# A change to a kernel

A Trainium2 kernel in Tile. Each change is traced through the code before it is run; then its result is given, and at the end why.

## The inputs

From the reference program:

~~~python
D_MODEL = 1024
BATCH = 1
SEQ = 512
DEPTH = 2
DEC_BATCH = 8
DEC_SEQ = 8
PAST_LEN = 4096
PAGE_SIZE = 128
N_MIXERS = 4
ALPHA = (2 * DEPTH) ** 0.25
BETA = (8 * DEPTH) ** -0.25
LN_EPS = 1e-5
RMS_EPS = 1e-5
S5_WIDTH = D_MODEL
S5_GROUP = 16
S5_GROUPS = S5_WIDTH // S5_GROUP
S5_STATE = 64
POOL_WIDTH = D_MODEL
POOL_WINDOWS = (2, 4, 8, 16)
POOL_GROUP = POOL_WIDTH // len(POOL_WINDOWS)
POOL_BUF = max(POOL_WINDOWS) - 1
CMLP_WIDTH = D_MODEL
CMLP_CHUNK = 128
CMLP_HEADS = 4
CMLP_HEAD_DIM = CMLP_WIDTH // CMLP_HEADS
SSD_INNER = 2 * D_MODEL
SSD_HEAD_DIM = 64
SSD_HEADS = SSD_INNER // SSD_HEAD_DIM
SSD_STATE = 128
SSD_GROUPS = 4
SSD_CONV = 4
SSD_CHUNK = 128
SSD_CONV_DIM = SSD_INNER + 2 * SSD_GROUPS * SSD_STATE
SSD_PROJ = SSD_INNER + SSD_CONV_DIM + SSD_HEADS
PEER_HEADS = 8
PEER_NKEYS = 128
PEER_EXPERTS = PEER_NKEYS * PEER_NKEYS
PEER_TOPK = 16
PEER_QDIM = 256
PEER_HALF = PEER_QDIM // 2
PEER_BLOCK = 128
kernel_name = 'hybrid_s5_pool_gmlp_ssd_peer_step'
~~~

The reference program's inputs, by name, type and shape:

~~~text
x_prompt: float32 [1, 512, 1024]
x_sample: float32 [8, 8, 1024]
state_s5_re: float32 [8, 64, 64]
state_s5_im: float32 [8, 64, 64]
state_pool: float32 [8, 15, 1024]
state_ssd_conv: float32 [8, 3, 3072]
state_ssd: float32 [8, 32, 64, 128]
s5_w_in: float32 [1024, 1024]
s5_a_re: float32 [64, 64]
s5_a_im: float32 [64, 64]
s5_log_dt: float32 [64]
s5_b_re: float32 [64, 64, 16]
s5_b_im: float32 [64, 64, 16]
s5_c_re: float32 [64, 16, 64]
s5_c_im: float32 [64, 16, 64]
s5_d: float32 [1024]
s5_w_glu: float32 [1024, 1024]
s5_b_glu: float32 [1024]
s5_w_out: float32 [1024, 1024]
pool_w_in: float32 [1024, 1024]
pool_w_grp: float32 [4, 256, 256]
pool_scale: float32 [1024]
pool_w_out: float32 [1024, 1024]
cmlp_w_in: float32 [1024, 2048]
cmlp_b_in: float32 [2048]
cmlp_ln_g: float32 [1024]
cmlp_ln_b: float32 [1024]
cmlp_w_s: float32 [4, 128, 128]
cmlp_b_s: float32 [4, 128]
cmlp_w_out: float32 [1024, 1024]
ssd_w_in: float32 [1024, 5152]
ssd_conv_w: float32 [4, 3072]
ssd_conv_b: float32 [3072]
ssd_dt_bias: float32 [32]
ssd_a_log: float32 [32]
ssd_d: float32 [32]
ssd_norm_g: float32 [2048]
ssd_w_out: float32 [2048, 1024]
ln1_g: float32 [2, 1024]
ln1_b: float32 [2, 1024]
ln2_g: float32 [2, 1024]
ln2_b: float32 [2, 1024]
peer_w_q: float32 [2, 1024, 2048]
peer_keys: float32 [2, 8, 2, 128, 128]
peer_u: float32 [2, 16384, 1024]
peer_v: float32 [2, 16384, 1024]
~~~

## The kernel

This version passes the check below. Parts that the changes do not touch are left out, as marked.

~~~python
from contextlib import ExitStack
import numpy as np
import concourse.bass as bass
import concourse.tile as tile
from concourse import mybir
F32 = mybir.dt.float32
F32R = mybir.dt.float32r
F16 = mybir.dt.float16
I32 = mybir.dt.int32
U32 = mybir.dt.uint32
AF = mybir.ActivationFunctionType
OP = mybir.AluOpType
X = mybir.AxisListType.X
PSUM = bass.MemoryType.PSUM
DRAM = bass.MemoryType.DRAM
D = 1024
KD = 8
SEQ = 512
NB = 8
TS = 64
NT = SEQ + TS
NC = 72
ND = 384
NX = 640
ALPHA = float(4.0 ** 0.25)
EPS = 1e-5
MAGIC = 12582912.0
GS = 16384.0
STEP = -1.0
CR0, CR, GC, PRE = -10.0, 6.5, 2.0, 1
OFF = [0, 16, 24, 29, 33, 36, 38, 40] + list(range(42, 50))
class Weights:
    def __init__(self, k, pool, srcs):
        self.k, self.pool, self.srcs = k, pool, srcs
        self.raw, self.hl = {}, {}
        self.nl = self.nh = self.ns = self.nu = 0
    def load(self, n):
        while self.nl < min(n, len(self.srcs)):
            src, nk = self.srcs[self.nl]
            t = self.pool.tile([128, KD, 128], F32, name="wr", bufs=3)
            self.k.nc.sync.dma_start(t[:, :nk], src)
            self.raw[self.nl] = t[:, :nk]
            self.nl += 1
    def high(self, n):
        while self.nh < min(n, len(self.srcs)):
            self.load(self.nh + 1)
            nk = self.srcs[self.nh][1]
            h = self.pool.tile([128, KD, 128], F32R, name="wh", bufs=2)
            self.k.nc.scalar.activation(h[:, :nk], self.raw[self.nh], AF.Copy)
            self.hl[self.nh] = [h]
            self.nh += 1
    def split(self, n):
        self.high(n)
        while self.ns < min(n, len(self.srcs)):
            nk = self.srcs[self.ns][1]
            h, l = self.hl[self.ns][0], self.pool.tile([128, KD, 128], F32R, name="wl", bufs=2)
            self.k.nc.vector.tensor_tensor(l[:, :nk], self.raw.pop(self.ns), h[:, :nk].bitcast(F32), op=OP.subtract)
            self.hl[self.ns].append(l)
            self.ns += 1
    def next(self, ahead=1):
        self.split(self.nu + 1)
        self.load(self.nu + 3)
        w = self.hl.pop(self.nu)
        self.nu += 1
        return w
    def next_raw(self):
        if self.nh > self.nu:
            return None
        self.load(self.nu + 3)
        w = self.raw.pop(self.nu)
        self.nu += 1
        self.nh = self.ns = self.nu
        return w
    def ahead(self, low=True):
        self.high(self.nu + 1)
        if low:
            self.split(self.nu + 1)
        self.load(self.nu + 3)
class K:
    def __init__(self, tc, I, O, dbg=None):
        self.tc, self.nc, self.I, self.O, self.dbg = tc, tc.nc, I, O, dbg or {}
        self.st = {}
    def mm(self, out, lhsT, rhs, start, stop):
        self.nc.tensor.matmul(out, lhsT, rhs, start=start, stop=stop)
    def split(self, h, l, src):
        self.nc.scalar.activation(h, src, AF.Copy)
        self.nc.vector.tensor_tensor(l, src, h.bitcast(F32), op=OP.subtract)
    def pool(self, st, name, **kw):
        kw = dict(bufs=1, side="right", reuse_waits="tile") | kw
        return st.enter_context(self.tc.tile_pool(name=name, **kw))
    def ps(self):
        return self.psa.tile([128, 512], F32, name="pa")
    def psB(self):
        return self.psb.tile([128, 512], F32, name="pb")
    def run(self):
        with ExitStack() as ctx:
# ... lines 97 to 99 left out
            P = lambda name, bufs=1, **kw: ctx.enter_context(tc.tile_pool(name=name, bufs=bufs, **kw))
# ... lines 101 to 105 left out
            srcs = [(I["w_in"][m], KD) for m in range(KD)] + [(I["w_glu"][m], KD) for m in range(KD)]
            for layer in range(2):
                if layer:
                    srcs += [(I["pw_in"][m], KD) for m in range(KD)] + [(I["w_grp"][m], 2) for m in range(KD)]
                srcs += [(I["w_q"][layer, c], KD) for c in range(16)] + [(I["U"][layer, a], KD) for a in range(128)]
            self.W = Weights(self, wp, srcs)
            self.consts()
            self.pt = self.passthrough()
            for layer in range(2):
                self.s5() if layer == 0 else self.pool_mixer()
                self.peer(layer)
    def consts(self):
        nc, c = self.nc, self.const
        V, G = nc.vector, nc.gpsimd
        it = c.tile([128, 128], I32, name="it")
        G.iota(it, pattern=[[1, 128]], base=0, channel_multiplier=-1)
        self.ident = c.tile([128, 128], F32, name="ident")
        V.tensor_scalar(self.ident, it, 0.0, None, op0=OP.is_equal)
        self.fold = c.tile([128, 128], F32, name="fold")
        V.tensor_scalar(it, it, 63, None, op0=OP.bitwise_and)
        V.tensor_scalar(self.fold, it, 0.0, None, op0=OP.is_equal)
        it2 = c.tile([128, 128], I32, name="it2")
        G.iota(it2, pattern=[[1, 128]], base=0, channel_multiplier=0)
        self.iota8 = c.tile([128, 128, 8], F16, name="iota8")
        V.tensor_copy(self.iota8, it2[:, :, None].to_broadcast([128, 128, 8]))
        self.off = c.tile([128, 2, 16], F16, name="off")
        for r in range(16):
            G.memset(self.off[:, 0, r:r + 1], float(OFF[r]))
            G.memset(self.off[:, 1, r:r + 1], float(OFF[r] - (OFF[r - 1] if r else 0)))
        self.iota16 = c.tile([128, 16], F16, name="iota16")
        V.tensor_copy(self.iota16, it2[:, :16])
    def passthrough(self):
        nc, I, O = self.nc, self.I, self.O
        Q = nc.sync
        z = self.const.tile([128, 512], F32, name="zero")
# ... lines 141 to 149 left out
        yield
        for b in range(NB):
            Q.dma_start(O["ssd_s"][b].rearrange("h p n -> (h p) n"), I["state_ssd"][b].rearrange("h p n -> (h p) n"))
            yield
    def proj(self, outs, w, xh, xl, nk=KD, k0=0):
        h, l = w
        for k in range(nk):
            for i, (a, b) in enumerate(((h, xh), (h, xl), (l, xh))):
                for o, sl in outs:
                    self.mm(o, a[:, k, :], b[:, k0 + k, sl], k == 0 and i == 0, k == nk - 1 and i == 2)
    def exp_(self, out, x, p, tag):
        V = self.nc.vector
        n = x.shape[1]
        m, r, q = (p.tile([128, n], F32, name=f"{tag}{i}") for i in range(3))
        ti = p.tile([128, n], I32, name=f"{tag}i")
        yield V.tensor_scalar(r, x, 88.0, -87.0, op0=OP.min, op1=OP.max)
        yield V.tensor_scalar(m, r, 1.4426950408889634, MAGIC, op0=OP.mult, op1=OP.add)
        yield V.tensor_scalar(m, m, MAGIC, None, op0=OP.subtract)
# ... lines 168 to 175 left out
    def sincos(self, sn, cs, ang, p):
        V = self.nc.vector
        n = ang.shape[1]
        m, r, z, s, c = (p.tile([128, n], F32, name=f"sc{i}") for i in range(5))
# ... lines 180 to 198 left out
        V.tensor_scalar(cs, cs, 1.0, None, op0=OP.add)
        yield V.scalar_tensor_tensor(sn, s, 2.0, c, op0=OP.mult, op1=OP.mult)
    def s5(self):
        tc, nc, I, O = self.tc, self.nc, self.I, self.O
        V, G, A, S = nc.vector, nc.gpsimd, nc.scalar, nc.sync
# ... lines 204 to 207 left out
        small = lambda n, w: p2.tile([128, w], F32, name=n)
# ... lines 209 to 211 left out
        br = p2.tile([128, 32, 16], F32, name="br"); bi = p2.tile([128, 32, 16], F32, name="bi")
        cr = p2.tile([128, 32, 16], F32, name="cr"); ci = p2.tile([128, 32, 16], F32, name="ci")
        xH = p2.tile([128, KD, NT], F32R, name="x0H"); xL = p2.tile([128, KD, NT], F32R, name="x0L")
        xraw = {}
        def xload(k):
            xraw[k] = p2.tile([128, NT], F32, name="xraw", bufs=3)
            S.dma_start(xraw[k], I["xT0"][:, k, :])
# ... lines 219 to 222 left out
        PW = p0.tile([128, 9, 2, 32], F32, name="PW")
        npw = p0.tile([128, 9, 32], F32, name="npw")
        CL = p1.tile([128, 32, 2, 9, 16], F32, name="CL")
        BT = p1.tile([128, 32, 2, 128], F32, name="BT")
        bb = p1.tile([128, 2, 32, 16], F32, name="bb")
        U8 = p1.tile([128, 64, NC], F32, name="U8")
        tb = p2.tile([128, 32, 16], F32, name="tb"); tg = p2.tile([128, 4, 9, 16], F32, name="tg")
        PR = p2.tile([128, 32, 2, 8], F32, name="PR"); PG = p2.tile([128, 32, 2, 9], F32, name="PG")
        bc = lambda a: a[:, :, None].to_broadcast([128, a.shape[1], 16])
        def cmul(E, outr, outi, ar, ai, b_r, b_i, t):
            E.tensor_tensor(outr, ar, b_r, op=OP.mult)
            E.tensor_tensor(t, ai, b_i, op=OP.mult)
            E.tensor_tensor(outr, outr, t, op=OP.subtract)
            E.tensor_tensor(outi, ar, b_i, op=OP.mult)
            E.tensor_tensor(t, ai, b_r, op=OP.mult)
            E.tensor_tensor(outi, outi, t, op=OP.add)
        def params():
# ... lines 240 to 264 left out
            tmp = p2.tile([128, 4, 32], F32, name="ptmp")
# ... lines 266 to 296 left out
            for q in range(8):
                BL = p2.tile([128, 2, 4, 8, 16], F32, name="BL", bufs=2)
# ... lines 299 to 317 left out
        du = self.dram.tile([D, NT], F32, name="du")
        duv = du.rearrange("(g j) (s c) -> s j g c", j=16, s=8)
        for m in range(KD):
# ... lines 321 to 326 left out
            uT = p2.tile([128, NT], F32, name="uT", bufs=2)
# ... lines 328 to 334 left out
        for _ in par:
# ... lines 336 to 338 left out
        HS = p2.tile([128, 73, 2, 32], F32, name="HS")
        SS = p2.tile([128, 8, 2, 32], F32, name="SS")
        S.dma_start(HS[:, :8].rearrange("p a b c -> p (a b c)"), I["h0"])
        G.memset(HS[:, 8], 0.0)
        Y = p2.tile([128, 64, NC], F32, name="Y")
        Tb = [p2.tile([128, 16, 128], F32, name=f"T{q}") for q in range(2)]
# ... lines 345 to 356 left out
        A1 = p0.tile([128, 2, 32], F32, name="A1"); A2 = p0.tile([128, 2, 32], F32, name="A2")
# ... lines 358 to 360 left out
        HF = p2.tile([128, 9, 2, 32], F32, name="HF")
        w1 = p2.tile([128, 8, 2, 32], F32, name="w1"); w2 = p2.tile([128, 8, 2, 32], F32, name="w2")
        def step(dst, h, si, n):
            V.tensor_tensor(w1[:, :n], A1[:, None].to_broadcast([128, n, 2, 32]), h, op=OP.mult)
            for q in range(2):
                V.tensor_tensor(w2[:, :n, q, :], A2[:, q:q + 1, :].to_broadcast([128, n, 32]), h[:, :, 1 - q, :], op=OP.mult)
            V.tensor_tensor(w1[:, :n], w1[:, :n], si, op=OP.add)
            V.tensor_tensor(dst, w1[:, :n], w2[:, :n], op=OP.add)
        for q in range(8, 72):
            step(HS[:, q + 1:q + 2], HS[:, q:q + 1], HS[:, q + 1:q + 2], 1)
        for q in range(5):
            if q < 4:
                BR = p2.tile([128, 2, 8, 4, 16], F32, name="BR")
                for ri in range(2):
                    A.activation(BR[:, ri], bb[:, ri, 8 * q:8 * q + 8, None, :].to_broadcast([128, 8, 4, 16]), AF.Copy)
                KT = p2.tile([128, 8, 128], F32, name="KT", bufs=2)
# ... lines 377 to 398 left out
        dy = self.dram.tile([D, 8, NC], F32, name="dy")
# ... lines 400 to 420 left out
        for a0, n in ((0, 2), (2, 4), (6, 4), (10, 4), (14, 4)):
# ... lines 422 to 424 left out
            hT = p0.tile([32, 4, 128], F32, name="hT", bufs=2)
            A.activation(hT[:, :n, :].rearrange("p a b -> p (a b)"), o[:32, :128 * n], AF.Copy)
            for a in range(n):
                nm = "s5_re" if a % 2 == 0 else "s5_im"
                dst = O[nm + "_p"][0] if a0 == 0 else O[nm + "_s"][(a0 + a - 2) // 2]
                G.dma_start(dst.rearrange("(g r) p -> g (r p)", r=2), hT[:, a, :])
        R2.close()
        R1.close()
        per = self.ctx.enter_context(tc.tile_pool(name="per", bufs=1, reuse_waits="tile"))
        self.x = per.tile([128, 5, D], F32, name="x")
        self.xH = per.tile([128, KD, NX], F32R, name="xH")
        self.xL = per.tile([128, KD, NX], F32R, name="xL")
        dsk = p0.tile([128, KD], F32, name="dsk"); bgl = p0.tile([128, KD], F32, name="bgl")
        S.dma_start(dsk, I["s5_d"]); S.dma_start(bgl, I["s5_b_glu"])
        oH, oL = self.xH, self.xL
        pw = self.pool(R0, "s5w")
        p5 = self.pool(R2, "s5f")
        gH = p5.tile([128, KD, NT], F32R, name="gH"); gL = p5.tile([128, KD, NT], F32R, name="gL")
        gg = p5.tile([128, KD, NT], F32, name="gg")
        for m in range(KD):
            yT = p5.tile([128, 8, NC], F32, name="yT", bufs=2)
            uT = p5.tile([128, NT], F32, name="uTr", bufs=2)
# ... lines 447 to 449 left out
            A.activation(gg[:, m, :], gg[:, m, :], AF.Gelu_apprx_tanh)
            self.split(gH[:, m], gL[:, m], gg[:, m, :])
        S.dma_start(self.x, I["x0"])
        self.out_load(I["w_out"], 0, pw)
        def gate(m, o):
            s_ = p5.tile([128, 8, NC], F32, name="sg", bufs=2)
            for q in range(2):
                A.activation(s_[:, 4 * q:4 * q + 4, :].rearrange("p a b -> p (a b)"), o[q][:, :288], AF.Sigmoid, bias=bgl[:, m:m + 1])
            og = p5.tile([128, NC, 8], F32, name="og", bufs=2)
            V.tensor_tensor(og.rearrange("p c s -> p s c"), gg[:, m, :].rearrange("p (s c) -> p s c", s=8), s_, op=OP.mult)
            ogf = og.rearrange("p c s -> p (c s)")
            self.split(oH[:, m, :SEQ], oL[:, m, :SEQ], ogf[:, TS:])
            self.split(oH[:, m, SEQ:].rearrange("p (r t) -> p r t", r=2), oL[:, m, SEQ:].rearrange("p (r t) -> p r t", r=2),
                       ogf[:, None, :TS].to_broadcast([128, 2, TS]))
        last = None
        for m in range(KD):
            w = self.W.next()
            o = [self.ps(), self.ps()]
            self.proj([(o[q][:, :288], slice(288 * q, 288 * q + 288)) for q in range(2)], w, gH, gL)
            self.W.ahead()
            if last:
                gate(*last)
# ... lines 472 to 476 left out
    def out_load(self, wsrc, layer, p):
        def part(i):
            t = p.tile([128, 512], F32, name="wor", bufs=6)
            self.nc.sync.dma_start(t, wsrc[i // KD, i % KD])
            return t
        self.wo = part, [part(i) for i in range(6)], self.ln_load("ln1", layer, p)
    def out_proj(self, layer):
        nc, I = self.nc, self.I
        oH, oL = self.xH, self.xL
        st = ExitStack()
        p = self.pool(st, f"wo{layer}")
        part, parts, ln = self.wo
        hl = {}
        def sp(i):
            while len(hl) < min(i + 1, 16):
                n = len(hl)
                h = p.tile([128, 512], F32R, name=f"woh{n}")
                l = p.tile([128, 512], F32R, name=f"wol{n}")
                self.split(h, l, parts[n])
                hl[n] = (h, l)
                if len(parts) < 16:
                    parts.append(part(len(parts)))
        sp(3)
        def res(tt):
            for half in range(2):
                o = self.ps()
                for k in range(KD):
                    sp(8 * half + k + 2)
                    h, l = hl[8 * half + k]
                    a, b = oH[:, k, 128 * tt:128 * tt + 128], oL[:, k, 128 * tt:128 * tt + 128]
                    self.mm(o, a, h, k == 0, False)
                    self.mm(o, a, l, False, False)
                    self.mm(o, b, h, False, k == KD - 1)
                xs = self.x[:, tt, 512 * half:512 * half + 512]
                yield nc.vector.scalar_tensor_tensor(xs, xs, ALPHA, o, op0=OP.mult, op1=OP.add)
                yield self.stats(tt, half, p)
        self.norms(res, ln, p, lambda tt: None, True)
        if f"x1_{layer}" in self.dbg:
            nc.sync.dma_start(self.dbg[f"x1_{layer}"], self.x)
        st.close()
    def ln_load(self, name, layer, p):
        nc, I = self.nc, self.I
        gain = p.tile([128, D], F32, name="gain"); bias = p.tile([128, D], F32, name="bias")
        nc.sync.dma_start(gain, I[name + "_g"][layer:layer + 1, :].to_broadcast([128, D]))
        nc.sync.dma_start(bias, I[name + "_b"][layer:layer + 1, :].to_broadcast([128, D]))
        return gain, bias
    def stats(self, tt, half, p):
        if half == 0:
            self.st[tt] = p.tile([128, 2, 6], F32, name=f"st{tt}")
        self.nc.vector.bn_stats(self.st[tt][:, half, :], self.x[:, tt, 512 * half:512 * half + 512])
    def layer_norm(self, tt, ln, p):
        V = self.nc.vector
        x = self.x[:, tt, :]
        v = p.tile([128, 5], F32, name="rs", bufs=2)
        ve, y, t, mv = v[:, 0:1], v[:, 1:2], v[:, 2:3], v[:, 3:5]
        yield V.bn_aggr(mv, self.st.pop(tt))
        yield V.tensor_scalar(ve, mv[:, 1:2], EPS, None, op0=OP.add)
        yi = y.bitcast(I32)
        yield V.tensor_scalar(yi, ve.bitcast(I32), 1, None, op0=OP.arith_shift_right)
        yield V.tensor_scalar(yi, yi, -1, 0x5f3759df, op0=OP.mult, op1=OP.add)
        for c in (-3.0, -12.0, -768.0):
            yield V.scalar_tensor_tensor(t, y, ve, y, op0=OP.mult, op1=OP.mult)
            yield V.scalar_tensor_tensor(y, t, c, y, op0=OP.add, op1=OP.mult)
        yield V.tensor_scalar(x, x, mv[:, 0:1], y, op0=OP.subtract, op1=OP.mult)
        yield V.scalar_tensor_tensor(x, x, -1.0 / 8192, ln[0], op0=OP.mult, op1=OP.mult)
        yield V.tensor_tensor(x, x, ln[1], op=OP.add)
    def norms(self, res, ln, p, then, transposed):
        run = {}
        def rest(tt):
            yield from self.layer_norm(tt, ln, p)
            then(tt)
            if transposed:
                yield from self.transpose_x(tt)
        for _ in res(0):
            pass
        for tt in range(5):
            a, b = rest(tt), res(tt + 1) if tt < 4 else iter(())
            c = run.pop(tt - 1, iter(()))
            for i, _ in enumerate(a):
                next(b, None)
                next(c, None)
                if i == 12:
                    break
            for _ in b:
                pass
            for _ in c:
                pass
            run[tt] = a
        for _ in run[4]:
            pass
    def transpose_x(self, tt):
        cols = slice(128 * tt, 128 * tt + 128)
        q = []
        for k0 in (0, 4):
            q.append(self.psB())
            for k in range(4):
                self.nc.tensor.transpose(q[-1][:, 128 * k:128 * k + 128], self.x[:, tt, 128 * (k0 + k):128 * (k0 + k) + 128], self.ident)
            self.nc.scalar.activation(self.xH[:, k0:k0 + 4, cols], q[-1].rearrange("p (k t) -> p k t", k=4), AF.Copy)
        yield
        for k0, o in zip((0, 4), q):
            h = self.xH[:, k0:k0 + 4, cols]
            yield self.nc.vector.tensor_tensor(self.xL[:, k0:k0 + 4, cols], o.rearrange("p (k t) -> p k t", k=4), h.bitcast(F32), op=OP.subtract)
    def pool_mixer(self):
        tc, nc, I, O = self.tc, self.nc, self.I, self.O
        V, G, A, S = nc.vector, nc.gpsimd, nc.scalar, nc.sync
        st, st2 = ExitStack(), ExitStack()
        po_ = self.pool(st, "pmo")
        oH, oL = self.xH, self.xL
        sc = po_.tile([128, KD], F32, name="sc")
        S.dma_start(sc, I["pool_scale"])
        p = self.pool(st2, "pm")
        cp = p.tile([128, KD, 16 + SEQ], F32, name="cp")
        cs = p.tile([128, KD, NB, 24], F32, name="cs")
        sp = p.tile([128, KD, NB, 15], F32, name="sp")
        S.dma_start(sp, I["pool_st"])
        S.dma_start(O["pool_s"][:, 0:7, :], I["state_pool"][:, 8:15, :])
        G.memset(cp[:, :, :16], 0.0)
        G.memset(cs[:, :, :, 0:1], 0.0)
        G.tensor_copy(cs[:, :, :, 1:16], sp)
        ci = p.tile([128, 16], I32, name="ci")
        cf = p.tile([128, 16], F32, name="cf")
        rc = p.tile([128, 4, 16], F32, name="rc")
        G.iota(ci, pattern=[[1, 16]], base=1, channel_multiplier=0)
        V.tensor_copy(cf, ci)
        for g in range(4):
            V.tensor_scalar(rc[:, g, :], cf, float(2 << g), None, op0=OP.min)
        V.reciprocal(rc, rc)
        pH = p.tile([128, KD, NT], F32R, name="pH"); pL = p.tile([128, KD, NT], F32R, name="pL")
        def windows(g):
            ms = slice(2 * g, 2 * g + 2)
            for buf, n, dst0 in ((cp, SEQ, 0), (cs, 8, SEQ)):
                sh = [128, 2, 16 + SEQ] if buf is cp else [128, 2, NB, 24]
                src, cut = buf[:, ms], lambda t, a, b: t[:, :, a:b] if buf is cp else t[:, :, :, a:b]
                cur = src
                for j in range(g + 1):
                    d = 1 << j
                    lo = 16 - ((2 << g) - (2 << j))
                    nx = p.tile(sh, F32, name=f"win{dst0}", bufs=2)
                    V.tensor_tensor(cut(nx, lo, 16 + n), cut(cur, lo, 16 + n), cut(cur, lo - d, 16 + n - d), op=OP.add)
                    cur = nx
                po = p.tile([128, 2, n] if buf is cp else [128, 2, NB, n], F32, name=f"po{dst0}", bufs=2)
                V.scalar_tensor_tensor(po, cut(cur, 16, 16 + n), 1.0 / (2 << g), cut(src, 16, 16 + n), op0=OP.mult, op1=OP.subtract)
                if buf is cp:
                    t = p.tile([128, 2, 16], F32, name="po16", bufs=2)
                    V.tensor_tensor(t, cur[:, :, 16:32], rc[:, g:g + 1, :].to_broadcast([128, 2, 16]), op=OP.mult)
                    V.tensor_tensor(po[:, :, :16], t, src[:, :, 16:32], op=OP.subtract)
                else:
                    po = po.rearrange("p m b t -> p m (b t)")
                w_ = n if buf is cp else TS
                self.split(pH[:, ms, dst0:dst0 + w_], pL[:, ms, dst0:dst0 + w_], po)
        for m in range(KD):
            w = self.W.next()
            o = [self.ps(), self.ps()]
            self.proj([(o[0], slice(0, SEQ)), (o[1][:, :TS], slice(SEQ, NT))], w, self.xH, self.xL)
            self.W.ahead()
            A.activation(cp[:, m, 16:], o[0], AF.Copy)
            A.activation(cs[:, m, :, 16:], o[1][:, :TS].rearrange("p (b t) -> p b t", b=NB), AF.Copy)
            if m % 2:
                windows(m // 2)
        def rows():
            for sample, n in ((False, 16), (True, TS)):
                row = p.tile([TS, D], F32, name="row", bufs=2)
                for h in range(2):
                    o = self.ps()
                    for a in range(4):
                        m = 4 * h + a
                        t = cp[:, m, SEQ:]
                        if sample:
                            t = p.tile([128, TS], F32, name="rt", bufs=2)
                            G.tensor_copy(t.rearrange("p (b t) -> p b t", b=NB), cs[:, m, :, 16:])
                        nc.tensor.transpose(o[:n, 128 * a:128 * a + 128], t, self.ident)
                    A.activation(row[:n, 512 * h:512 * h + 512], o[:n, :], AF.Copy)
                if not sample:
                    S.dma_start(O["pool_p"][0], row[1:16, :])
                else:
                    for b in range(NB):
                        S.dma_start(O["pool_s"][b, 7:15, :], row[8 * b:8 * b + 8, :])
        self.out_load(I["pw_out"], 1, po_)
        for m in range(KD):
            if m == 6:
                rows()
            w = self.W.next()
            o = [self.ps(), self.ps()]
            self.proj([(o[0], slice(0, SEQ)), (o[1][:, :TS], slice(SEQ, NT))], w, pH, pL, nk=2, k0=2 * (m // 2))
            self.W.ahead()
            s_ = sc[:, m:m + 1]
            A.activation(oH[:, m, :SEQ], o[0], AF.Copy, scale=s_)
            V.scalar_tensor_tensor(oL[:, m, :SEQ], o[0], s_, oH[:, m, :SEQ].bitcast(F32), op0=OP.mult, op1=OP.subtract)
            o2 = o[1][:, None, :TS].to_broadcast([128, 2, TS])
            h2, l2 = (t[:, m, SEQ:].rearrange("p (r t) -> p r t", r=2) for t in (oH, oL))
            A.activation(h2, o2, AF.Copy, scale=s_)
            V.scalar_tensor_tensor(l2, o2, s_, h2.bitcast(F32), op0=OP.mult, op1=OP.subtract)
        st2.close()
        self.out_proj(1)
        st.close()
    def peer(self, layer):
        tc, nc, I = self.tc, self.nc, self.I
        V, G, A, S = nc.vector, nc.gpsimd, nc.scalar, nc.sync
        st, rt, rk, rq, ct = (ExitStack() for _ in range(5))
        pg = self.pool(st, "pg")
        gidx = pg.tile([128, 2, 128], I32, name="gidx")
        ggate = pg.tile([128, 2, 128], F32, name="ggate")
        acc = pg.tile([128, 2, D], F32, name="acc")
        gs = self.gather(layer, pg, gidx, ggate, acc)
        GD = self.dram.tile([12, 128, 128, 32], F32, name=f"GD{layer}")
        SD = self.dram.tile([128, 128, ND], F32, name=f"SD{layer}")
        pv = self.pool(st, "pv")
        p2 = self.pool(rt, "pr2")
        xT = p2.tile([128, KD, ND], F32, name="xT")
        G.tensor_tensor(xT, self.xH[:, :, :ND].bitcast(F32), self.xL[:, :, :ND].bitcast(F32), op=OP.add)
        pr = self.pool(rk, "pr")
        tv = pr.tile([128, 5, 16, 16], F32, name="tv")
        ti = pr.tile([128, 5, 16, 16], U32, name="ti")
        pq = self.pool(rq, "pq")
        kraw, khl = {}, {}
        def kload(q):
            kraw[q] = pq.tile([128, 4, 128], F32, name="kraw", bufs=2)
            S.dma_start(kraw[q], I["keysT"][layer][:, 4 * q:4 * q + 4])
        def ksplit(q):
            h = pq.tile([128, 4, 128], F32R, name="kH", bufs=2); l = pq.tile([128, 4, 128], F32R, name="kL", bufs=2)
            self.split(h, l, kraw[q])
            khl[q] = (h, l)
        kload(0)
        kload(1)
        def scores(c, qH, qL):
            o = [self.psB(), self.psB()]
            kH, kL = khl[c // 4]
            sc = pq.tile([128, 5, 128], F32, name="sc", bufs=3)
            for tt in range(5):
                ts = slice(128 * tt, 128 * tt + 128)
                d = o[tt // 4][:, 128 * (tt % 4):128 * (tt % 4) + 128]
                self.mm(d, qH[:, ts], kH[:, c % 4, :], True, False)
                self.mm(d, qH[:, ts], kL[:, c % 4, :], False, False)
                self.mm(d, qL[:, ts], kH[:, c % 4, :], False, True)
            A.activation(sc[:, :4].rearrange("p a b -> p (a b)"), o[0], AF.Copy)
            A.activation(sc[:, 4], o[1][:, :128], AF.Copy)
            return sc
        def tops(c, sc):
            self.top16([(sc[:, tt], tv[:, tt, c], ti[:, tt, c]) for tt in range(5)])
        prev = prev2 = None
        for c in range(16):
            w = self.W.next()
            o = [self.ps(), self.ps()]
            self.proj([(o[q][:, :320], slice(320 * q, 320 * q + 320)) for q in range(2)], w, self.xH, self.xL)
            self.W.ahead()
            if c % 4 == 0:
                ksplit(c // 4)
                if c // 4 + 2 < 4:
                    kload(c // 4 + 2)
            if layer == 0:
                next(self.pt, None)
            if prev:
                s_ = (c - 1, scores(c - 1, *prev))
            qH = pq.tile([128, NX], F32R, name="qH", bufs=2); qL = pq.tile([128, NX], F32R, name="qL", bufs=2)
            for q in range(2):
                self.split(qH[:, 320 * q:320 * q + 320], qL[:, 320 * q:320 * q + 320], o[q][:, :320])
            if prev2:
                tops(*prev2)
            prev2 = s_ if prev else None
            prev = (qH, qL)
        s_ = (15, scores(15, *prev))
        tops(*prev2)
        tops(*s_)
        rq.close()
        bg = self.routing(tv, ti, p2, rk, gidx, ggate, GD)
        self.gready = False
        pulled, nsteps = 0, 384
        credit, gcredit, done = CR0, 0.0, False
        NP, last = 0, None
        def spill():
            n, o = last
            g = p2.tile([128, ND], F32, name="g", bufs=3)
            A.activation(g, o[:, :ND], AF.Gelu_apprx_tanh)
            A.dma_start(SD[n], g)
        while not done:
            credit += CR
            o = self.psB()
            w = self.W.next_raw()
            if w is None:
                self.proj([(o[:, :ND], slice(0, ND))], self.W.next(), self.xH, self.xL)
            else:
                for k in range(KD):
                    self.mm(o[:, :ND], w[:, k, :], xT[:, k, :], k == 0, k == KD - 1)
            if last:
                spill()
# ... lines 762 to 765 left out
            while gcredit >= 1:
                next(gs, None)
                gcredit -= 1
                credit -= 1.25
                pulled += 1
            while credit > 0 and not done:
                c = next(bg, None)
                if c is None:
                    done = True
                elif c == STEP:
                    break
                else:
                    credit -= c
        self.W.ahead()
        spill()
        before = pulled
        rt.close()
        pe = self.pool(ct, "pe")
        ab = [self.ps() for _ in range(6)]
        NA = 4
        Gt = {}
        spilled = list(range(NP))
        fresh = list(range(NP, 128))
        nf = len(fresh)
        i = j = 0
        seq = []
        while i < len(spilled) or j < nf:
            if j < nf and (i >= len(spilled) or j * len(spilled) <= i * nf):
                seq.append(("f", fresh[j])); j += 1
            else:
                seq.append(("s", spilled[i])); i += 1
        vraw, sraw, vhl = {}, {}, {}
        def gtile(kind, a):
            key = (kind, a // NA)
            if key not in Gt:
                t = pe.tile([128, 12, NA, 32], F32, name="Gt" + kind, bufs=2)
                a0 = a // NA * NA
                S.dma_start(t.rearrange("p k a t -> p k (a t)"), GD[:, :, a0:a0 + NA, :].rearrange("k b a t -> b k (a t)"))
                Gt[key] = t
            return Gt[key][:, :, a % NA, :]
        def vload(n):
            if n < 128 and n not in vraw:
                kind, a = seq[n]
                t = pv.tile([128, D], F32, name="vr", bufs=3)
                S.dma_start(t, I[f"peer_v{layer}"][128 * a:128 * a + 128, :])
                vraw[n] = t
                if kind == "s":
                    g = pe.tile([128, ND], F32, name="gs", bufs=3)
                    S.dma_start(g, SD[a])
                    sraw[a] = g
                gtile(kind, a)
        def vsplit(n):
            if n < 128 and n not in vhl:
                h = pe.tile([128, D], F32R, name="vh", bufs=2)
                l = pe.tile([128, D], F32R, name="vl", bufs=2)
                self.split(h, l, vraw[n])
                vhl[n] = (h, l)
        def sstep():
            w = self.W.next()
            o = self.psB()
            self.proj([(o[:, :ND], slice(0, ND))], w, self.xH, self.xL)
            self.W.ahead()
            g = pe.tile([128, ND], F32, name="g", bufs=PRE + 1)
            A.activation(g, o[:, :ND], AF.Gelu_apprx_tanh)
            return g
        def weights(n, g):
            kind, a = seq[n]
            k12 = lambda t: t.rearrange("p (k t) -> p k t", k=12)
            V.tensor_tensor(k12(g), k12(g), gtile(kind, a), op=OP.mult)
            wh = pe.tile([128, ND], F32R, name="wwh", bufs=2); wl = pe.tile([128, ND], F32R, name="wwl", bufs=2)
            self.split(wh, wl, g)
            return wh, wl
        def vprod(n, w):
            wh, wl = w
            h, l = vhl.pop(n)
            for tt in range(3):
                ts = slice(128 * tt, 128 * tt + 128)
                for i, (a, b) in enumerate(((wh, h), (wh, l), (wl, h))):
                    for q in range(2):
                        self.mm(ab[2 * tt + q], a[:, ts], b[:, 512 * q:512 * q + 512], n == 0 and i == 0, n == 127 and i == 2)
        for n in range(3):
            vload(n)
# ... lines 848 to 851 left out
        for n in fn[:PRE]:
            fr[n] = sstep()
        wt = weights(0, fr.pop(0) if seq[0][0] == "f" else sraw.pop(seq[0][1]))
        for n in range(128):
            vload(n + 3)
            vsplit(n + 1)
            if nxt < len(fn) and fn[nxt - PRE + 1] <= n + 2:
                fr[fn[nxt]] = sstep()
                nxt += 1
            vprod(n, wt)
            if n + 1 < 128:
                kind, a = seq[n + 1]
                wt = weights(n + 1, fr.pop(n + 1) if kind == "f" else sraw.pop(a))
            while pulled < before + (nsteps - before) * (n + 1) / 128:
                next(gs, None)
                pulled += 1
        for _ in gs:
            pass
        ln = self.ln_load("ln2", layer, pe)
        def ffn(tt):
            for h in range(2):
                xs = self.x[:, tt, 512 * h:512 * h + 512]
                if tt < 3:
                    o = ab[2 * tt + h]
                elif tt == 3:
                    o = acc[:, 0, 512 * h:512 * h + 512]
                else:
                    o = self.psB()
                    self.mm(o, self.fold, acc[:, 1, 512 * h:512 * h + 512], True, True)
                yield V.scalar_tensor_tensor(xs, xs, ALPHA, o, op0=OP.mult, op1=OP.add)
                yield self.stats(tt, h, pe)
        self.norms(ffn, ln, pe, lambda tt: None if layer == 0 else S.dma_start(self.O["y"][:, tt], self.x[:, tt]), layer == 0)
        if f"x2_{layer}" in self.dbg:
            S.dma_start(self.dbg[f"x2_{layer}"], self.x)
        ct.close()
        st.close()
    def top16(self, sets):
        V = self.nc.vector
        for s, v, i in sets:
            V.max(v[:, 0:8], s)
        for s, v, i in sets:
            V.max_index(i[:, 0:8], v[:, 0:8], s)
        for s, v, i in sets:
            V.match_replace(s, v[:, 0:8], s, -3.0e38)
        for s, v, i in sets:
            V.max(v[:, 8:16], s)
        for s, v, i in sets:
            V.max_index(i[:, 8:16], v[:, 8:16], s)
    def routing(self, tv, ti, p, rk, gidx, ggate, GD):
        nc = self.nc
        V, A, S = nc.vector, nc.scalar, nc.sync
        i1T = p.tile([128, ND], F16, name="i1T"); i2T = p.tile([128, ND], F16, name="i2T")
        gH = p.tile([128, ND], F16, name="gH"); gL = p.tile([128, ND], F16, name="gL")
        st = ExitStack()
        p2 = self.pool(st, "st2")
        r = {}
        for u in range(2):
            yield from self.stage2(tv[:, 3 + u:4 + u], ti[:, 3 + u:4 + u], 1, p2, r)
            f = p2.tile([128, 128], F32, name="idf")
            V.scalar_tensor_tensor(f, r["i1"][:, 0], 128.0, r["i2"][:, 0], op0=OP.mult, op1=OP.add)
            if u == 0:
                V.tensor_copy(gidx[:, 0], f)
                V.tensor_copy(ggate[:, 0], r["gate"][:, 0])
            else:
                for q in range(2):
                    rows = slice(64 * q, 64 * q + 64)
                    V.tensor_copy(gidx[rows, 1, :64], f[rows, rows])
                    V.tensor_copy(ggate[rows, 1, :64], r["gate"][rows, 0, rows])
            self.gready = True
            yield 0.8
        for tt in range(3):
            yield from self.stage2(tv[:, tt:tt + 1], ti[:, tt:tt + 1], 1, p2, r)
            yield STEP
            o = self.ps()
            for a, t in enumerate((r["i1"], r["i2"], r["gate"])):
                nc.tensor.transpose(o[:, 128 * a:128 * a + 128], t[:, 0], self.ident)
            ts = slice(128 * tt, 128 * tt + 128)
            A.activation(i1T[:, ts], o[:, 0:128], AF.Copy)
            A.activation(i2T[:, ts], o[:, 128:256], AF.Copy)
            A.activation(gH[:, ts], o[:, 256:384], AF.Copy, scale=GS)
            V.scalar_tensor_tensor(gL[:, ts], o[:, 256:384], GS, gH[:, ts], op0=OP.mult, op1=OP.subtract)
        st.close()
        rk.close()
        yield STEP
        sh = [128, 128, 8]
        stg = None
        ph = self.pool(st, "hots")
        def hots(i):
            ts = slice(8 * i, 8 * i + 8)
            bcs = lambda t: t[:, None, ts].to_broadcast(sh)
            Bm = ph.tile(sh, F16, name="Bm", bufs=2); Am = ph.tile(sh, F16, name="Am", bufs=1)
            AH = ph.tile(sh, F16, name="AH", bufs=2); AL = ph.tile(sh, F16, name="AL", bufs=2)
            V.tensor_tensor(Bm, self.iota8, bcs(i2T), op=OP.is_equal)
            V.tensor_tensor(Am, self.iota8, bcs(i1T), op=OP.is_equal)
            V.tensor_tensor(AH, Am, bcs(gH), op=OP.mult)
            V.tensor_tensor(AL, Am, bcs(gL), op=OP.mult)
            return Bm, AH, AL
        prev = None
        for i in range(49):
            new = hots(i) if i < 48 else None
            if i:
                if (i - 1) % 4 == 0:
                    stg = ph.tile([128, 128, 32], F32, name="stg", bufs=2)
                Bm, AH, AL = prev
                for t4 in range(2):
                    o = self.ps()
                    for t in range(4):
                        d = o[:, 128 * t:128 * t + 128]
                        self.mm(d, Bm[:, :, 4 * t4 + t], AH[:, :, 4 * t4 + t], True, False)
                        self.mm(d, Bm[:, :, 4 * t4 + t], AL[:, :, 4 * t4 + t], False, True)
                    t0 = 8 * ((i - 1) % 4) + 4 * t4
                    A.activation(stg[:, :, t0:t0 + 4].rearrange("p a t -> p t a"), o.rearrange("p (t a) -> p t a", t=4), AF.Copy, scale=1.0 / GS)
                if i % 4 == 0:
                    S.dma_start(GD[i // 4 - 1], stg)
            prev = new
            yield 2.4
        st.close()
    def stage2(self, tv, ti, nt, p, out):
        nc = self.nc
        V, A = nc.vector, nc.scalar
        n8 = 8 * nt
        T = lambda n, w, dt=F32: p.tile([128, 8, w], dt, name=n)[:, :n8]
        v = tv.rearrange("p t (h s) k -> p (t h) s k", s=2)
        ids = p.tile([128, 8, 2, 16], F16, name="ids")[:, :n8]
# ... lines 976 to 994 left out
        rep, hot, prod = (p.tile([128, 8, 16, 16], F16, name=k)[:, :n8] for k in ("rep", "hot", "prod"))
        def total(t, o):
            n = 16
            while n > 2:
                n //= 2
                V.tensor_tensor(t[:, :, :, :n], t[:, :, :, :n], t[:, :, :, n:2 * n], op=OP.add)
                yield 0.6 * nt * n / 8
            V.tensor_tensor(o, t[:, :, :, 0], t[:, :, :, 1], op=OP.add)
# ... lines 1003 to 1017 left out
        V.tensor_tensor(gt, gt, sm.to_broadcast([128, n8, 16]), op=OP.mult)
# ... lines 1019 to 1028 left out
    def gather(self, layer, p, gidx, ggate, acc):
        nc, I = self.nc, self.I
        V, A = nc.vector, nc.scalar
        act = p.tile([128, 2, 128], F32, name="gact")
        def rows(table, u, j):
            t = p.tile([128, D], F32, name="grow", bufs=6)
            nc.gpsimd.indirect_dma_start(out=t, out_offset=None, in_=table,
                                         in_offset=bass.IndirectOffsetOnAxis(ap=gidx[:, u, j:j + 1], axis=0))
            return t
# ... lines 1038 to 1054 left out
def prep(inputs):
    a = {k: np.asarray(v) for k, v in inputs.items()}
    C = np.ascontiguousarray
    X = np.concatenate([a["x_prompt"][0], a["x_sample"].reshape(TS, D)], 0)
# ... lines 1059 to 1088 left out
OUTS = {
# ... lines 1090 to 1093 left out
def kernel(**inputs):
# ... lines 1095 to 1098 left out
    I = {n: nc.dram_tensor("in_" + n, v.shape, mybir.dt.from_np(v.dtype), kind="ExternalInput").ap() for n, v in arrays.items()}
    O = {n: nc.dram_tensor("out_" + n, v, F32, kind="ExternalOutput").ap() for n, v in OUTS.items()}
# ... lines 1101 to 1108 left out
~~~

## The check

Each version is built for the chip and then run in the instruction-level simulator with its race detector on. The run must end, and the outputs must be finite and agree with the reference within bounds. A version can fail by a data race, a semaphore race, a deadlock, NaN or inf, wrong values, a read of memory that it has not written, or a refusal by the build. The simulator fills memory that was never written with NaN and refuses most reads of bytes that still belong to an earlier tile. Tile gives a tile its slot at its first write; tiles of one tag take their slots in the order in which the code first writes them, while other ready work may be reordered; a deadlock over slots is found when the kernel is built.

## Change 1, to the kernel above

~~~diff
--- before.py
+++ after.py
@@ -79,7 +79,7 @@
 class K:
     def __init__(self, tc, I, O, dbg=None):
         self.tc, self.nc, self.I, self.O, self.dbg = tc, tc.nc, I, O, dbg or {}
-        self.st = {}
+        self.st, self.pre = {}, []
     def mm(self, out, lhsT, rhs, start, stop):
         self.nc.tensor.matmul(out, lhsT, rhs, start=start, stop=stop)
     def split(self, h, l, src):
@@ -510,7 +510,7 @@
                 xs = self.x[:, tt, 512 * half:512 * half + 512]
                 yield nc.vector.scalar_tensor_tensor(xs, xs, ALPHA, o, op0=OP.mult, op1=OP.add)
                 yield self.stats(tt, half, p)
-        self.norms(res, ln, p, lambda tt: None, True)
+        self.norms(res, ln, p, lambda tt: None, True, False)
         if f"x1_{layer}" in self.dbg:
             nc.sync.dma_start(self.dbg[f"x1_{layer}"], self.x)
         st.close()
@@ -540,7 +540,23 @@
         yield V.tensor_scalar(x, x, mv[:, 0:1], y, op0=OP.subtract, op1=OP.mult)
         yield V.scalar_tensor_tensor(x, x, -1.0 / 8192, ln[0], op0=OP.mult, op1=OP.mult)
         yield V.tensor_tensor(x, x, ln[1], op=OP.add)
-    def norms(self, res, ln, p, then, transposed):
+    def early(self):
+        w, o = self.W.next(), self.ps()
+        self.proj([(o[:, :ND], slice(0, ND))], w, self.xH, self.xL)
+        self.pre.append((w, o))
+        if len(self.pre) == 1:
+            self.W.ahead()
+    def projected(self, n):
+        if self.pre:
+            w, o = self.pre.pop(0)
+            outs = [(self.ps()[:, :NT - ND], slice(ND, NT))]
+            self.proj(outs, w, self.xH, self.xL)
+            outs.insert(0, (o[:, :ND], slice(0, ND)))
+        else:
+            outs = [(self.ps()[:, :b - a], slice(a, b)) for a, b in ((0, n), (n, NT))]
+            self.proj(outs, self.W.next(), self.xH, self.xL)
+        return outs
+    def norms(self, res, ln, p, then, transposed, beside):
         run = {}
         def rest(tt):
             yield from self.layer_norm(tt, ln, p)
@@ -553,14 +569,18 @@
             a, b = rest(tt), res(tt + 1) if tt < 4 else iter(())
             c = run.pop(tt - 1, iter(()))
             for i, _ in enumerate(a):
-                next(b, None)
-                next(c, None)
+                if beside:
+                    next(b, None)
+                if i in (0, 8, 10):
+                    next(c, None)
                 if i == 12:
                     break
             for _ in b:
                 pass
             for _ in c:
                 pass
+            if transposed and tt > 2:
+                self.early()
             run[tt] = a
         for _ in run[4]:
             pass
@@ -603,7 +623,7 @@
         V.reciprocal(rc, rc)
         pH = p.tile([128, KD, NT], F32R, name="pH"); pL = p.tile([128, KD, NT], F32R, name="pL")
         def windows(g):
-            ms = slice(2 * g, 2 * g + 2)
+            ms, out = slice(2 * g, 2 * g + 2), []
             for buf, n, dst0 in ((cp, SEQ, 0), (cs, 8, SEQ)):
                 sh = [128, 2, 16 + SEQ] if buf is cp else [128, 2, NB, 24]
                 src, cut = buf[:, ms], lambda t, a, b: t[:, :, a:b] if buf is cp else t[:, :, :, a:b]
@@ -623,16 +643,20 @@
                 else:
                     po = po.rearrange("p m b t -> p m (b t)")
                 w_ = n if buf is cp else TS
-                self.split(pH[:, ms, dst0:dst0 + w_], pL[:, ms, dst0:dst0 + w_], po)
+                sp_ = pH[:, ms, dst0:dst0 + w_], pL[:, ms, dst0:dst0 + w_], po
+                out.append(lambda sp_=sp_: self.split(*sp_))
+            return out
+        late = []
         for m in range(KD):
-            w = self.W.next()
-            o = [self.ps(), self.ps()]
-            self.proj([(o[0], slice(0, SEQ)), (o[1][:, :TS], slice(SEQ, NT))], w, self.xH, self.xL)
+            outs = self.projected(ND)
             self.W.ahead()
-            A.activation(cp[:, m, 16:], o[0], AF.Copy)
-            A.activation(cs[:, m, :, 16:], o[1][:, :TS].rearrange("p (b t) -> p b t", b=NB), AF.Copy)
-            if m % 2:
-                windows(m // 2)
+            (a, _), (b, _) = outs
+            A.activation(cp[:, m, 16:16 + ND], a, AF.Copy)
+            A.activation(cp[:, m, 16 + ND:], b[:, :SEQ - ND], AF.Copy)
+            A.activation(cs[:, m, :, 16:], b[:, SEQ - ND:].rearrange("p (b t) -> p b t", b=NB), AF.Copy)
+            for f in late:
+                f()
+            late = windows(m // 2) if m % 2 else []
         def rows():
             for sample, n in ((False, 16), (True, TS)):
                 row = p.tile([TS, D], F32, name="row", bufs=2)
@@ -653,6 +677,9 @@
                         S.dma_start(O["pool_s"][b, 7:15, :], row[8 * b:8 * b + 8, :])
         self.out_load(I["pw_out"], 1, po_)
         for m in range(KD):
+            if m == 3:
+                for f in late:
+                    f()
             if m == 6:
                 rows()
             w = self.W.next()
@@ -703,11 +730,12 @@
             kH, kL = khl[c // 4]
             sc = pq.tile([128, 5, 128], F32, name="sc", bufs=3)
             for tt in range(5):
-                ts = slice(128 * tt, 128 * tt + 128)
-                d = o[tt // 4][:, 128 * (tt % 4):128 * (tt % 4) + 128]
-                self.mm(d, qH[:, ts], kH[:, c % 4, :], True, False)
-                self.mm(d, qH[:, ts], kL[:, c % 4, :], False, False)
-                self.mm(d, qL[:, ts], kH[:, c % 4, :], False, True)
+                n = 128 if tt < 4 else TS
+                ts = slice(128 * tt, 128 * tt + n)
+                for r0 in range(0, 128, n):
+                    d = o[tt // 4][r0:r0 + n, 128 * (tt % 4):128 * (tt % 4) + 128]
+                    for i, (a, b) in enumerate(((qH, kH), (qH, kL), (qL, kH))):
+                        self.mm(d, a[:, ts], b[:, c % 4, :], i == 0, i == 2)
             A.activation(sc[:, :4].rearrange("p a b -> p (a b)"), o[0], AF.Copy)
             A.activation(sc[:, 4], o[1][:, :128], AF.Copy)
             return sc
@@ -715,9 +743,7 @@
             self.top16([(sc[:, tt], tv[:, tt, c], ti[:, tt, c]) for tt in range(5)])
         prev = prev2 = None
         for c in range(16):
-            w = self.W.next()
-            o = [self.ps(), self.ps()]
-            self.proj([(o[q][:, :320], slice(320 * q, 320 * q + 320)) for q in range(2)], w, self.xH, self.xL)
+            outs = self.projected(NT // 2)
             self.W.ahead()
             if c % 4 == 0:
                 ksplit(c // 4)
@@ -727,9 +753,9 @@
                 next(self.pt, None)
             if prev:
                 s_ = (c - 1, scores(c - 1, *prev))
-            qH = pq.tile([128, NX], F32R, name="qH", bufs=2); qL = pq.tile([128, NX], F32R, name="qL", bufs=2)
-            for q in range(2):
-                self.split(qH[:, 320 * q:320 * q + 320], qL[:, 320 * q:320 * q + 320], o[q][:, :320])
+            qH = pq.tile([128, NT], F32R, name="qH", bufs=2); qL = pq.tile([128, NT], F32R, name="qL", bufs=2)
+            for o, cols in outs:
+                self.split(qH[:, cols], qL[:, cols], o)
             if prev2:
                 tops(*prev2)
             prev2 = s_ if prev else None
@@ -880,7 +906,7 @@
                     self.mm(o, self.fold, acc[:, 1, 512 * h:512 * h + 512], True, True)
                 yield V.scalar_tensor_tensor(xs, xs, ALPHA, o, op0=OP.mult, op1=OP.add)
                 yield self.stats(tt, h, pe)
-        self.norms(ffn, ln, pe, lambda tt: None if layer == 0 else S.dma_start(self.O["y"][:, tt], self.x[:, tt]), layer == 0)
+        self.norms(ffn, ln, pe, lambda tt: None if layer == 0 else S.dma_start(self.O["y"][:, tt], self.x[:, tt]), layer == 0, True)
         if f"x2_{layer}" in self.dbg:
             S.dma_start(self.dbg[f"x2_{layer}"], self.x)
         ct.close()
~~~

### Trace

1. Hunks in order.
- `K.__init__` adds the list `self.pre`.
- `out_proj` and `peer` pass a new argument `beside` to `norms` (False and True).
- `early` projects columns 0:384 for one weight into a `pa` bank and keeps `(w, o)`. `projected` finishes 384:576, or does both ranges.
- `norms` steps `c` only at i = 0, 8, 10, steps `b` only if `beside`, and calls `early` at tt = 3 and 4. This touches tags `pa`, `pb`, `wr`, `wh`, `wl`.
- `windows` returns deferred splits into `pH`/`pL`. The pool loop copies PSUM in three pieces, and the last splits run at m == 3 of the second loop.
- `scores` replaces the fifth 128-row product by two 64-row products at partitions 0 and 64 of `o[1]`.
- `qH`/`qL` shrink from 640 to 576 columns.

2. Generator counts in `norms`. `layer_norm` yields 1 (`bn_aggr`) + 1 + 2 + 6 + 3 = 13 times, so i = 12 is its last yield and the break leaves `rest(tt)` before `transpose_x`. In the next trip, `next(c)` at i = 0 issues the transposes and both copies to `xH`. At i = 8 it issues the first subtraction and at i = 10 the second. `for _ in c` ends it. Nothing is skipped.

3. Does `early` read complete columns? At tt = 3, `c = run.pop(2)` is drained before the call, and tiles 0 and 1 were drained at tt = 1 and 2. Thus `xH`/`xL` columns 0:384 hold the new values. Reading `slice(0, ND)` closes this. Columns 384:576 are read only in `projected`, after `for _ in run[4]`.

4. Weight slots, `wh` and `wl` with bufs=2. Number the weights from the first early one.
- First `early`: `next` takes weight 0, which an earlier `ahead` prepared, and loads up to 2. `ahead` splits 1 and loads 3 into the slot of raw 0, already split.
- Second `early`: `next` takes 1, with no `ahead`, so both `wh` slots are held.
- First `projected` finishes weight 0, and the following `self.W.ahead()` splits 2 into its slot. The last reader of weight 0 is already written in the code.
- Second `projected` uses 1. The third calls `next` and takes 2, and its `ahead` splits 3 into the slot of 1.

No circular wait appears. The source order also fits: `w_q[0]` after `w_glu`, `pw_in` after `U[0]`, `w_q[1]` after `w_grp`. `peer(1)` has `transposed` False, so no early call runs off the list.

5. PSUM tag `pa`. In `ffn`, `ab` takes six tiles. At tt = 3 the early tile is the seventh, and `ab[0]` was last read in `res(0)`. At tt = 4 the next one follows `ab[1]`, also read there. In `out_proj`, `res(4)` is fully written before the first early call. The two held banks plus one or two new ones fit the six that `ab` already needs at once. The pool lines are left out, but `ab` shows that number.

6. PSUM tag `pb` in `ffn` at tt = 3. Order in code:
- i = 0: `res(4)` takes a `pb`, multiplies by `fold`, and the vector op reads it; then the two transposes of tile 2 take two `pb` tiles.
- i = 2: `res(4)` takes another `pb`.
- i = 8: the first subtraction releases a transpose tile.

If `pb` has two slots, the matmul of i = 2 waits for a subtraction written later. Is that a cycle? The subtraction reads `o` and `h`, both written at i = 0, and writes `xL` columns of tile 2. It needs neither the i = 2 matmul nor its reader. It is ready work and may be ordered ahead of the stalled vector op. No cycle closes.

7. Deferred splits. `lambda sp_=sp_` binds each tuple. `windows(0)` is written at m = 1 and its splits at m = 2; groups 1 and 2 follow at m = 4 and 6. `windows(3)` is written at m = 7. The second loop reads k0 = 0 at m = 0, 1; 2 at m = 2, 3; 4 at m = 4, 5; and 6 at m = 6, 7. The m == 3 flush precedes the first read of group 3 at m = 6. `po` has bufs=2 and each pair is consumed before two further allocations.

8. Pool copies. `a` is 384 wide and fills `cp` 16:400. `b[:, :128]` fills 400:528. `b[:, 128:192]` is 64 wide and fills eight by eight in `cs`. Both branches of `projected` return this order with n = ND. In `peer`, the other branch gives 0:288 and 288:576, and the split uses `cols`, so `qH` is written over 0:576 every time.

9. `scores`, tt = 4. `ts = slice(512, 576)` lies inside the new `qH`. The removed columns 576:640 duplicated the sample rows (`to_broadcast([128, 2, TS])`), so repeating the product at r0 = 0 and 64 gives the same values. Each start flag clears its own two quadrants, so the groups do not disturb each other and all 128 partitions of `o[1][:, :128]` are written before `sc[:, 4]` reads them.

10. Legality of those two matmuls. Operands are F32R: `a` is `qH`/`qL`, `b` is `kH`/`kL`. For r0 = 64 the output is `o[1][64:128, 0:128]`, 64 stationary columns at partition 64. The Trainium skill's TensorE page takes the column tile from the output's start partition and says that a disagreeing position is refused, so this asks for column tile 64, the upper two column groups. The skill's PSUM page says that a float32r matmul forces col_grp=0xf, all four groups. Can a full mask coexist with column tile 64? A 128-column mask starting at partition 64 would run past partition 127, so the instruction would need the partial mask that float32r does not get. No other printed F32R product writes above partition 0: `proj`, `res` and `vprod` all use 128 columns from 0. This is an instruction-form conflict in every run of `scores`. The skill does not state outright that the builder rejects it, so doubt remains.

11. Remaining places. `self.st, self.pre = {}, []` is set before use. SBUF use falls with `qH`/`qL`. `self.pre` is empty on entry to each `early` pair because two `projected` calls consume both.

12. Weighing. Slots, banks, column ranges and deferred writes all close on printed lines. The one place that does not close is `d = o[tt // 4][r0:r0 + n, ...]` with r0 = 64 on F32R operands. The forecast is that the build refuses that matmul, ahead of any run; if it is accepted, the remaining code should pass.

Verdict before the run: the build refuses it (chance of passing: 42 in 100).

### Result

The version deadlocked.

~~~text
DeadlockException: Deadlock detected!
Tile pb_16347 (needed by I-16348, InstMatmult from kernel.py::84) is waiting for a slot of tag 'pb' (without tag= or offset=, a tile's tag is its name) of pool 'psb' (bufs=2); all of that tag's slots are held by pb_16331, pb_16337.
If the tiles on a line above must be live at the same time, raise bufs= for their tag or give some of them another tag.
  line 1127, in kernel: with tile.TileContext(nc) as tc:
~~~

## Trying a fix

Tag `pb` has two slots. Their holders, pb_16331 and pb_16337, fit the transpose tiles of `transpose_x(2)`: six numbers apart, for one tile, four transposes and one copy. I-16348 fits the second `fold` product of `ffn(4)`, which asks for pb_16347 at i = 2 of trip tt = 3. Each holder is last read by a subtraction, now written at i = 8 and i = 10 because of `if i in (0, 8, 10):`. Step 6 counts this correctly but trusts reordering to free a slot; the build found no such order. Before the change, the first subtraction stood at i = 1, ahead of the request. A repair must put a release there again. `out_proj` takes no `pb` in `res`, so its late steps can stay; only `beside` needs the earlier ones.

~~~diff
--- before.py
+++ after.py
@@ -572,5 +572,5 @@
                 if beside:
                     next(b, None)
-                if i in (0, 8, 10):
+                if i in ((0, 1, 2) if beside else (0, 8, 10)):
                     next(c, None)
                 if i == 12:
~~~

In `ffn`, the subtractions return to i = 1 and i = 2, so pb_16331's slot is released in code order before the second `fold` product asks for it, as in the passing kernel. No tile or space is added. The `pa` banks and weights held by `early` still close by count. What may have been hidden is the 64-partition F32R product in `scores`: tracing got past it, but no run has tested it. Passing is likely. Chance of passing: 82 in 100.

The patched version was refused by the build.

~~~text
DOES NOT COMPILE: (Matmult: I-3609)Source Kernel "kernel:"File "kernel.py",line 84 [INTERNAL_ERROR] [NCC_IXCG864] ISA check failed
 6# 0x0000560D33ECE59B in bin/walrus_driver
[cut]
~~~

### A second try, on top of the first

The slot fault is gone: the kernel now gets through Tile, and a refusal hidden behind the deadlock shows. The message, cut at its end, names a Matmult, I-3609, issued at line 84, the shared line in `mm`, and an ISA check; it does not name the caller. Step 10 points to the likely one: `d = o[tt // 4][r0:r0 + n, ...]` at r0 = 64 puts a 64-column F32R product at PSUM partition 64, while float32r forces all four column groups. `for r0 in range(0, 128, n):` set this off; the other F32R products, as printed, start at partition 0. A repair can fill 128 partitions from 0. Retaining 640 columns in `qH`/`qL` and copying the sample columns there does so, while `projected` still computes only 576.

~~~diff
--- before.py
+++ after.py
@@ -731,10 +731,8 @@
             sc = pq.tile([128, 5, 128], F32, name="sc", bufs=3)
             for tt in range(5):
-                n = 128 if tt < 4 else TS
-                ts = slice(128 * tt, 128 * tt + n)
-                for r0 in range(0, 128, n):
-                    d = o[tt // 4][r0:r0 + n, 128 * (tt % 4):128 * (tt % 4) + 128]
-                    for i, (a, b) in enumerate(((qH, kH), (qH, kL), (qL, kH))):
-                        self.mm(d, a[:, ts], b[:, c % 4, :], i == 0, i == 2)
+                ts = slice(128 * tt, 128 * tt + 128)
+                d = o[tt // 4][:, 128 * (tt % 4):128 * (tt % 4) + 128]
+                for i, (a, b) in enumerate(((qH, kH), (qH, kL), (qL, kH))):
+                    self.mm(d, a[:, ts], b[:, c % 4, :], i == 0, i == 2)
             A.activation(sc[:, :4].rearrange("p a b -> p (a b)"), o[0], AF.Copy)
             A.activation(sc[:, 4], o[1][:, :128], AF.Copy)
@@ -754,7 +752,8 @@
             if prev:
                 s_ = (c - 1, scores(c - 1, *prev))
-            qH = pq.tile([128, NT], F32R, name="qH", bufs=2); qL = pq.tile([128, NT], F32R, name="qL", bufs=2)
+            qH = pq.tile([128, NX], F32R, name="qH", bufs=2); qL = pq.tile([128, NX], F32R, name="qL", bufs=2)
             for o, cols in outs:
                 self.split(qH[:, cols], qL[:, cols], o)
+            self.split(qH[:, NT:], qL[:, NT:], o[:, SEQ - cols.start:])
             if prev2:
                 tops(*prev2)
~~~

The fifth score product again has 128 stationary columns at partition 0, the form that passed before. After the loop, `o` and `cols` are the last piece: offset 224 of 288 or 128 of 192, so exactly 64 sample columns fill 576:640. The tiles return to their earlier 640 columns, so space is that of the passing kernel. Remaining risk: I-3609 belongs to another product, or later checks find a fault. Passing is likely. Chance of passing: 84 in 100.

The patched version passed the check.

The runs confirm both faults: the slot wait ended with the first patch, the ISA refusal with the second, whose hunks were tested only together; the patched version was not run on a chip. It cures both. It gives up the later subtractions in `ffn`, the two 64-row products and the 576-column `qH`/`qL`. The narrower projection, the early projections and the deferred splits stay. The first try's "A repair must put a release there again" is too strict: asking for the second `fold` tile only after the first subtraction should also put a release ahead of the request. No other printed place needs mending.

## Why change 1 failed

The first message gives the deciding rule: a request waits while live tiles hold every slot of its tag. Under the kernel's `tc.manual_schedule()` each engine keeps the written order, so the subtraction that releases a slot, written later, does not come ahead of the vector op that reads the second `fold` product, and that op waits for the matmul that asks for the slot. Calling `next(c, None)` on every i protected these lines before. The second refusal fits the rule that step 10 drew from the Trainium skill, though the cut message names neither the caller nor the field; full-height products from partition 0 kept the old `scores` clear of it.

On a chip. The build stops while the instructions are being ordered, so no program exists and nothing reaches a chip.

The trace in hindsight. Step 6 listed the right order, then closed with "It is ready work and may be ordered ahead of the stalled vector op. No cycle closes." Under the kernel's `tc.manual_schedule()` there is no such permission. Step 12 repeated the error in "Slots, banks, column ranges and deferred writes all close on printed lines." Step 6 also left "If `pb` has two slots" open. If `ab` holds its six one-bank tiles in `pa` at once, as step 5 takes it, the eight banks on the Trainium skill's PSUM page leave at most two for `pb`. Comparing the old per-i `next(c, None)` with i = 8 would have shown the release moving past the request.

Step 10's suspicion held, but its refusal came second: ordering by Tile stopped the build before the ISA check could. Hence "ahead of any run" was right for that fault, while "if it is accepted, the remaining code should pass" was wrong. The patched version has no half-height F32R product.

To carry over. When a change delays the last use of tiles that share a tag, or moves a request for that tag earlier, list each request and release of that tag in code order. Under `tc.manual_schedule()`, a request that finds every slot held by tiles whose release is written later should be treated as a probable deadlock, not trusted to reordering. A second suspicion about an instruction's form should be kept, since the first failure can hide it.
